# A change to a kernel

A Trainium2 kernel in raw Bass. Each change is traced through the code before it is run; then its result is given, and at the end why.

## The inputs

From the reference program:

~~~python
D_MODEL = 1024
BATCH = 1
SEQ = 512
DEPTH = 1
MEM_LEN = 256
RET_HEADS = 4
RET_HEAD_DIM = 128
RET_WIDTH = RET_HEADS * RET_HEAD_DIM
DIFF_HEADS = 4
DIFF_HALF_DIM = 64
DIFF_V_DIM = 2 * DIFF_HALF_DIM
DIFF_WIDTH = DIFF_HEADS * DIFF_V_DIM
MIX_WIDTH = RET_WIDTH + DIFF_WIDTH
IN_COLS = 4 * RET_WIDTH + 3 * DIFF_WIDTH
MEM_HEADS = 4
MEM_HEAD_DIM = D_MODEL // MEM_HEADS
D_FF = 2816
CHUNK = 128
Q_BLOCK = 128
EPS = 1e-6
NEG_BIG = -1e30
NEG_INF = -1e30
BIG = 1e30
NSA_HEADS = 16
NSA_GROUPS = 4
NSA_HPG = NSA_HEADS // NSA_GROUPS
NSA_DH = 64
NSA_SCALE = NSA_DH ** -0.5
CMP_BLOCK = 32
CMP_STRIDE = 16
CMP_HIDDEN = 128
SEL_BLOCK = 64
SEL_TOPK = 16
N_LOCAL_FORCED = 2
WINDOW = 512
SEL_QBLOCK = 32
WIN_QBLOCK = 128
ML_HEADS = 4
ML_DH = 128
ML_CHUNK = 64
CONV_WIDTH = 4
MEM_DH = 128
MEM_SCALE = MEM_DH ** -0.5
D_FF_2 = -(-8 * D_MODEL // (3 * 256)) * 256
N_BRANCH = 3
NSA_Q = NSA_HEADS * NSA_DH
NSA_KV = NSA_GROUPS * NSA_DH
ML_W = ML_HEADS * ML_DH
def setup_inputs(seed=0):
    out = dict(first_inputs(seed))
    for name, value in second_inputs(seed + 1).items():
        if name != "x":
            out[name + "_2"] = value
    return out
def setup_inputs(seed=0):
    import zlib
    import numpy as np
    out = dict(_drawn_inputs(seed))
    spreads = {}
    factors = {'norm_ffn1': 3.304,
     'ret_norm': 5.545,
     'diff_q_norm': 4.184,
     'diff_k_norm': 4.155,
     'diff_norm': 3.497,
     'norm_mem_q': 8.0,
     'norm_mem_kv': 8.0,
     'mem_q_norm': 8.0,
     'mem_k_norm': 8.0,
     'norm_ffn2': 6.054,
     'cmp_pe_k_2': 64.0,
     'ml_conv_b_2': 28.545,
     'g_mem_2': 5.377,
     'cmp_w1_k_2': 5.018,
     'cmp_w2_k_2': 5.064,
     'cmp_pe_v_2': 8.0,
     'ml_head_g_2': 8.0}
    for name, (base, spread) in spreads.items():
        noise = np.random.default_rng([zlib.crc32(name.encode()), seed]).standard_normal(out[name].shape)
        drawn = base * np.exp(spread * noise) if base else spread * noise
        out[name] = __import__('jax').numpy.asarray(drawn.astype(out[name].dtype))
    for name, factor in factors.items():
        out[name] = (out[name] * factor).astype(out[name].dtype)
    return out
~~~

## The kernel

This version passes the check below. Parts that the changes do not touch are left out, as marked.

~~~python
from contextlib import ExitStack, contextmanager
import numpy as np
import concourse.bass as bass
from concourse import mybir
F32 = mybir.dt.float32
F32R = mybir.dt.float32r
ACT = mybir.ActivationFunctionType
ALU = mybir.AluOpType
AX = mybir.AxisListType
P = 128
D = 1024
T = 512
# ... lines 13 to 20 left out
HEADS = 4
# ... lines 22 to 26 left out
RING = 4
# ... lines 28 to 50 left out
FFN_UP = dict(products=4, splits=4, highs=4, free0=2, free1=2)
DOWN = len(CHUNKS) * KD
FFN_DOWN = dict(products=DOWN, splits=DOWN, highs=DOWN, hhis=KF, hlos=KF, squares=KD, sums=KD,
                **{f"free{b}": 1 for b in range(8)})
OUT_X = dict(products=8, splits=8, highs=8, hhis=KD, hlos=KD, xs=8, squares=8, sums=8)
OUT_Z = dict(products=8, splits=8, highs=8, hhis=KD, hlos=KD, free0=4, free1=4, squares=8, sums=8)
# ... lines 57 to 59 left out
MIX = dict(products=36, splits=36, highs=36, free0=8, free1=8, free2=7, free3=2, free4=25, free5=25, free6=17, free7=9,
# ... lines 61 to 65 left out
MEM1 = dict(products=6, splits=2, highs=2, free0=2, free1=1, free2=1, stats=2, free3=2, sqs=2, rcp=2, rinv=2,
# ... lines 67 to 69 left out
CMP = dict(products=4, splits=4, highs=4, free0=2, free1=2, dve=2, acts=2, stats=2, free3=2, turned=2, free6=2)
NP = NJ // 2
NSA = dict(products=4, splits=4, highs=4, free0=1, free1=1, free2=1, free3=1 + NP, heads=1, twins=1,
# ... lines 73 to 76 left out
ML = dict(products=4, splits=4, highs=4, free0=2, free1=1, free2=1, heads=1, dve=15, convs=2, exps=4, scores=4, free4=2,
          free5=2, outs=1, turned=1, free6=1, free7=1, sqs=1, stats=1, free3=1, rcp=1, rinv=1, cats=1)
MEM2 = dict(products=3, splits=1, highs=1, free0=1, free1=1, free2=1, scores=4, free4=2, free5=2, negmax=4, exps=4,
            dve=4, probs=4, turned=4, free6=4, outs=1, free7=1)
MERGE = dict(products=6, splits=3, highs=3, free0=3, free1=3, dve=2)
# ... lines 82 to 90 left out
def slots_used(panels):
    return panels if panels <= SLOTS else RING
# ... lines 93 to 99 left out
    def at(self, name, more=0):
        value = self.base.get(name, 0) + more
        if self.turn is not None and self.events.get(name, 0):
            value = self.turn * self.events[name] + value
        return value
# ... lines 105 to 117 left out
def build(nc, xT, memT, mem2T, par, con, tab, headtab, w8, w7, w4, gatew, cmpw1, cmpw2, outT):
    with ExitStack() as ctx:
# ... lines 120 to 133 left out
        slot = [sb(f"slot{s}", KD, P) for s in range(RING)]
# ... lines 135 to 242 left out
        highs = sem("panel_high_parts")
        splits = sem("panels_split")
# ... lines 245 to 248 left out
        def _(sp):
# ... lines 250 to 252 left out
            before = RING
            for phase, (turns, events, ktiles) in enumerate(STREAM):
# ... lines 255 to 257 left out
                if events is MIX:
                    at = panel[8]
                    for p in range(36):
                        sp.wait_ge(products, n.at("products", p + 1 - RING))
                        dst, i, d = slot[p % RING][:, :, :], (p - 8) // 5, (p - 8) % 5
# ... lines 263 to 272 left out
                        sp.dma_start(dst, src).then_inc(loaded[p % RING], 16)
                    panel[8] += 36
                    before = RING
# ... lines 276 to 289 left out
                        sp.dma_start(slot[s][:, 0:k, :], src).then_inc(loaded[s], 16)
                for k in per:
                    panel[k] += per[k] * (turns - first)
                before = c
            n.past(ADD_Z_LAST)
            done = TOTAL["xs"] - KD
            for k in range(KD):
                sp.wait_ge(xs, done + k + 1)
                sp.dma_start(outT[k], x[:, k, :]).then_inc(stored, 16)
            sp.wait_ge(stored, 16 * KD)
        @block.gpsimd
        def _(pool):
            n = Counts()
            for z in (pc[:, :, :], nought):
                last = pool.memset(z, 0.0)
            last.then_inc(zeros_set, 1)
            def clear_sum(stat):
                pool.wait_ge(stats, n.at("stats", stat))
                pool.memset(ssum[:, :], 0.0).then_inc(cleared, 1)
            def add_square(k, parity, width=T):
                pool.wait_ge(squares, n.at("squares", k + 1))
                pool.wait_ge(sums, n.at("sums", k))
                pool.tensor_tensor(ssum[:, 0:width], ssum[:, 0:width], sq[:, parity, 0:width],
                                   ALU.add).then_inc(sums, 1)
            def sum_tiles(stat, width=T):
                clear_sum(stat)
                pool.wait_ge(cleared, n.at("cleared", 1))
                for k in range(KD):
                    add_square(k, k % 2, width)
            def split(nth, j, product=None, kt=KD, load=1):
                if product != "act":
                    pool.wait_ge(loaded[j], 16 * n.at(f"loads{j}", load))
                    pool.wait_ge(products, n.at("products", product))
                w, (high, low) = slot[j][:, 0:kt, :], (parts[nth % 2][:, c, 0:kt, :] for c in range(2))
                if product != "act":
                    pool.tensor_tensor(high, w, nought.unsqueeze(2).to_broadcast([P, KD, P]), ALU.add).then_inc(highs, 1)
                pool.wait_ge(highs, n.at("highs", nth + 1))
                pool.tensor_tensor(low, w, high.bitcast(F32), ALU.subtract).then_inc(splits, 1)
            def split_turns(turns, events, panels, last=None, between=None):
                with n.turns(pool, turns, events) as i:
                    for nth, j in enumerate(panels):
                        split(nth, j, "act" if last is None else last[nth] if nth < 2 else panels[nth - 2] + 1)
                        if nth == 1 and between is not None:
                            between(i)
            def cleared_before_turns():
                clear_sum(0)
                n.past(CLEAR)
                pool.wait_ge(cleared, n.at("cleared"))
            def ffn(memory=False):
                if memory:
                    for j in range(4):
                        if j == 2:
                            sum_tiles(0, M)
                            n.past(SQUARES)
                        split(j, j, "act")
                    n.past(FFN_UP)
                split_turns(KF // 2 - memory, FFN_UP, range(4))
                if memory:
                    n.past(MEM_NORM)
                for q in range(DOWN):
                    if q == 2:
                        cleared_before_turns()
                    split(q, q % RING, "act", CHUNKS[q // KD])
                    if q >= DOWN - 6:
                        add_square(q - DOWN + 6, q % 2)
                for k in range(6, KD):
                    add_square(k, k % 2)
                n.past(FFN_DOWN)
            def out_product(events):
                cleared_before_turns()
                for q in range(KD):
                    split(q, q % RING, "act")
                    if q >= 2:
                        add_square(q - 2, q % 2)
                for k in range(KD - 2, KD):
                    add_square(k, k % 2)
                n.past(events)
            sum_tiles(0)
            n.past(SQUARES)
            n.past(NORM)
# ... lines 370 to 376 stand in the diff
            clear_sum(0)
            pool.wait_ge(cleared, n.at("cleared", 1))
            for p in range(30, 36):
                split(p, p % RING, "act")
                add_square(p - 30, p % 2)
            for k in range(KD - 2, KD):
                add_square(k, k % 2)
            n.past(MIX)
            n.past(NORM)
            split_turns(HEADS, MEM1, (2, 3), (-3, -2))
            out_product(OUT_X)
            n.past(NORM)
            ffn(True)
            sum_tiles(1)
            n.past(RESCALE)
            n.past(NORM)
            n.past(GATES)
            for j in range(4):
                split(j, j, j - 1 if j >= 2 else 0)
            n.past(CMP)
            pool.wait_ge(free[3], n.at("free3"))
            pool.wait_ge(free[6], n.at("free6"))
            def group_gates(i):
                pool.wait_ge(outs, n.at("outs"))
                pool.wait_ge(probs, n.at("probs"))
                pool.wait_ge(acts, n.at("acts"))
                pool.tensor_copy(kc2[:, :], kc_all.rearrange("p (g b) -> p g b", g=GROUPS)[:, bass.ds(i, 1), :].rearrange("p a b -> p (a b)"))
                pool.tensor_copy(vb[:, :, :].rearrange("p a b -> p (a b)"),
                                 vb_all[:, bass.ds(i, 1), :].rearrange("p a b -> p (a b)"))
                pool.tensor_copy(ggate[:, :, :], gates[:, :, bass.ds(i * 12, 12)]).then_inc(heads, 1)
            split_turns(GROUPS, NSA, range(4), (-1, 0), group_gates)
            n.past(SPREAD)
            split_turns(HEADS, ML, range(4), (0, 0))
            with n.turns(pool, HEADS, MEM2):
                split(0, 0, -1)
            split_turns(KD, MERGE, (0, 2, 4))
            out_product(OUT_Z)
            sum_tiles(1)
            n.past(ADD_Z)
            n.past(NORM)
            ffn()
        @block.tensor
        def _(pe):
            n = Counts()
            def panel(j, out, moving, stationary_tokens=False, k0=0, ks_=KD, start=True, stop=True, load=1):
                pe.wait_ge(loaded[j], 16 * n.at(f"loads{j}", load))
                if stationary_tokens:
                    for t in range(moving.shape[2] // P):
                        for k in range(ks_):
                            mm = pe.matmul(out(t), moving[:, k, t * P:(t + 1) * P], slot[j][:, k, :],
                                           start=(k == 0), stop=(k == ks_ - 1))
                else:
                    for k in range(ks_):
                        mm = pe.matmul(out, slot[j][:, k, :], moving[:, k0 + k, :],
                                       start=(start and k == 0), stop=(stop and k == ks_ - 1))
                mm.then_inc(products, 1)
            def h_panel(nth, out, stationary_tokens=False, ready=None, between=None, moving=(hhi, hlo),
                        kt=KD, start=True, stop=True):
                high, low = (parts[nth % 2][:, c, :, :] for c in range(2))
                mhi, mlo = moving
                pe.wait_ge(splits, n.at("splits", nth + 1))
                if stationary_tokens:
                    for t in range(TT):
                        tokens = slice(t * P, (t + 1) * P)
                        if t >= 1 and between is not None:
                            between(t)
                        for k in range(KD):
                            pe.matmul(out(t), mhi[:, k, tokens], high[:, k, :], start=(k == 0), stop=False)
                            pe.matmul(out(t), mhi[:, k, tokens], low[:, k, :], start=False, stop=False)
                            mm = pe.matmul(out(t), mlo[:, k, tokens], high[:, k, :], start=False, stop=(k == KD - 1))
                else:
                    for k in range(kt):
                        if ready is not None:
                            pe.wait_ge(hhis, ready - kt + k + 1)
                        pe.matmul(out, high[:, k, :], mhi[:, k, :], start=(start and k == 0), stop=False)
                        pe.matmul(out, low[:, k, :], mhi[:, k, :], start=False, stop=False)
                    if between is not None:
                        between()
                    for k in range(kt):
                        if ready is not None:
# ... lines 457 to 532 left out
            def values(p, banks, ready=None):
                q, (high, low) = p % 4, (parts[p % 2][:, c, :, :] for c in range(2))
                pe.wait_ge(splits, n.at("splits", p + 1))
# ... lines 536 to 555 left out
            def dense(p, a, b):
                out, (high, low) = bank[(p - 8) % 3][:, :], (parts[p % 2][:, c, :, :] for c in range(2))
                if a == 0:
                    pe.wait_ge(splits, n.at("splits", p + 1))
# ... lines 560 to 630 left out
            for i in range(HEADS):
                q, k, rq, rk, rg = range(8 + 5 * i, 13 + 5 * i)
# ... lines 633 to 667 left out
                dense(rq, 0, 5)
                column_sums(NORM_K[i], halves)
                dense(rq, 5, 11)
                spread(NORM_K[i], 2)
                dense(rq, 11, 17)
                paired_scores(i, 0)
                dense(rq, 17, 24)
                paired_scores(i, 1)
                dense(rk, 0, 8)
                paired_scores(i, 2)
                dense(rk, 8, 11)
                turn_row(i, 0)
                dense(rk, 11, 19)
                paired_scores(i, 3)
                dense(rk, 19, 22)
                turn_row(i, 1)
                dense(rk, 22, 24)
                dense(rg, 0, 8)
                turn_row(i, 2)
                dense(rg, 8, 18)
                turn_row(i, 3)
                dense(rg, 18, 23)
                paired_out(i)
                dense(rg, 23, 24)
            def late(p, a, b, low_parts=False):
                out, (high, low) = bank[(p - 8) % 3][:, :], (parts[p % 2][:, c, :, :] for c in range(2))
                if a == 0 and not low_parts:
                    pe.wait_ge(splits, n.at("splits", p + 1))
# ... lines 696 to 994 left out
        def _(act):
# ... lines 996 to 1015 left out
            def high_part(nth, j, product, load=1, kt=KD):
                act.wait_ge(loaded[j], 16 * n.at(f"loads{j}", load))
                if product is not None:
                    act.wait_ge(products, n.at("products", product))
                act.activation(parts[nth % 2][:, 0, 0:kt, :], slot[j][:, 0:kt, :], ACT.Copy).then_inc(highs, 1)
            def out_product(source, written, count, events, square_of):
                for q in range(2):
                    high_part(q, q, 0)
# ... lines 1024 to 1026 left out
                for q in range(2, KD):
                    high_part(q, q % RING, q - 1, load=1 + q // RING)
# ... lines 1029 to 1039 left out
            def norm(ffn=False):
                if ffn:
                    for u in range(2):
                        high_part(u, u, u - RING if n.base.get("products", 0) else None)
# ... lines 1044 to 1048 left out
            def ffn_up():
                for part in EARLY:
                    last = part == EARLY[-1]
                    with n.turns(act, part[0], FFN_UP):
                        for u in range(2):
                            if u == 0:
                                high_part(2, 2, 1)
                            elif not last:
                                high_part(4, 0, 3, load=2)
# ... lines 1058 to 1060 left out
                            if u == 0:
                                high_part(3, 3, 2)
                            elif not last:
                                high_part(5, 1, 4, load=2)
                    act.wait_ge(free[1], n.at("free1"))
                    for k in part[1]:
                        act.activation(stores[0][0][:, k, :], hid[:, k, :], ACT.Copy).then_inc(hhis, 1)
            def x_square_down(m):
                act.wait_ge(free[m], n.at(f"free{m}", 1))
                square(m, m % 2, x[:, m, :])
            def z_square_down(m):
                act.wait_ge(products, n.at("products", DOWN - KD + m + 1))
                square(m, m % 2, bank[m][:, :])
                copy(big8[:, m, :], bank[m][:, :], m)
            def ffn_down(square_of, memory=False):
                def hidden_highs(c, since=0, until=None):
                    k0 = sum(CHUNKS[:c])
                    for k in range(since, until or CHUNKS[c]):
                        act.activation(stores[c % 2][0][:, k, :], hid[:, k0 + k, :], ACT.Copy).then_inc(hhis, 1)
                high_part(0, 0, -1, kt=CHUNKS[0])
                high_part(1, 1, 0, kt=CHUNKS[0])
                n.past(CLEAR)
                for q in range(2, DOWN):
                    high_part(q, q % RING, q - 1, load=1 + q // RING, kt=CHUNKS[q // KD])
                    if q == 2 and memory:
                        root(0)
                        n.past(MEM_NORM)
                    if q == 3:
                        act.wait_ge(free[1], n.at("free1"))
                        hidden_highs(1, 0, 4)
                    if q == 4:
                        hidden_highs(1, 4)
                    if q == KD + 2:
                        hidden_highs(2)
                    if q == 2 * KD + 2:
                        hidden_highs(3)
                    if q >= DOWN - 6:
                        square_of(q - DOWN + 6)
                for k in range(6, KD):
                    square_of(k)
                n.past(FFN_DOWN)
            def ffn_of_memory(loads):
                act.wait_ge(mem_loaded, 16 * loads)
                for k in range(KD):
                    square(k, k % 2, memh[:, k, :])
                n.past(SQUARES)
                ffn_up()
                ffn_down(x_square_down, memory=True)
            def exponential(k, width):
                act.wait_ge(negmaxs, n.at("negmax", k + 1))
                act.activation(ex[:, k % 3, 0:width], sc[:, k % 2, 0:width], ACT.Exp, bias=negmax[:, k % 2:k % 2 + 1],
                               accum_out=esum[:, k % 3:k % 3 + 1]).then_inc(exps, 1)
            def place_turned(k, i, blocks):
                act.wait_ge(turned, n.at("turned", k + 1))
                copy(PT[:, 0:blocks, i * P:(i + 1) * P],
                     bank[6][:, 0:blocks * P].rearrange("p (a b) -> p a b", a=blocks), 6)
            act.wait_ge(x_loaded, 16)
            for k in range(KD):
                square(k, k % 2, x[:, k, :], first=True)
            n.past(SQUARES)
            norm(ffn=True)
            ffn_of_memory(1)
            norm()
            def head_squares(v, b, out, gain):
                if v >= 2:
                    act.wait_ge(stats, n.at("stats", v))
                act.activation(sqh[:, v % 2, :], bank[b][:, :], ACT.Square).then_inc(sqs, 1)
                copy(out, bank[b][:, :], b, gain)
            def head_root(v, w=1):
                act.wait_ge(rcp, n.at("rcp", v + 1))
                if w == 2:
                    act.activation(rinv[:, :].rearrange("p (a b) -> p a b", b=64),
                                   ms[:, 0:8].unsqueeze(2).to_broadcast([P, 8, 64]), ACT.Sqrt).then_inc(rinvs, 1)
                else:
                    act.activation(root_ms[:, 0:4], ms[:, 0:4], ACT.Sqrt).then_inc(rinvs, 1)
            def row_exponentials(i, row):
                act.wait_ge(negmaxs, n.at("negmax", 4 * i + row + 1))
                for m in range(2):
                    a, width = 2 * (row % 2) + m, (row + 1) * P
                    act.activation(exm[a][:, 0:width], scm[a][:, 0:width], ACT.Exp, bias=negmax4[:, a:a + 1],
                                   accum_out=esum[:, a:a + 1]).then_inc(exps, 1)
            def load_decay(i):
                act.dma_start(decay, headtab[i]).then_inc(decays, 16)
            def load_slope(i):
# ... lines 1145 to 1150 stand in the diff
            act.wait_ge(dves, n.at("dve", 2))
            act.wait_ge(stats, n.at("stats", 1))
            act.activation(le, bank[3][:, 0:2], ACT.Exp).then_inc(free[3], 1)
            act.wait_ge(products, n.at("products", 8))
            for t in range(TT):
                copy(vd[:, t, :], bank[4 + t][:, :], 4 + t)
            for i in range(HEADS):
                q, k, rq, rk, rg = range(8 + 5 * i, 13 + 5 * i)
                if i >= 1:
# ... lines 1160 to 1170 stand in the diff
                    load_decay(i)
                    head_squares(NORM_R[i - 1], 7, hid[:, i - 1, :], params[:, C_RET:C_RET + 1])
# ... lines 1173 to 1184 stand in the diff
                row_exponentials(i, 2)
# ... lines 1186 to 1191 stand in the diff
                place_turned(4 * i + 2, 2, 3)
                place_turned(4 * i + 3, 3, 4)
            i = HEADS - 1
            rg = 12 + 5 * i
            act.wait_ge(outs, n.at("outs", 2 * i + 1))
            head_squares(NORM_D[i], 7, hid[:, i + HEADS, :], dn_gain)
            act.wait_ge(products, n.at("products", rg + 1))
            act.wait_ge(cats, n.at("cats", i))
            act.activation(silu[:, 0, :], bank[(rg - 8) % 3][:, :], ACT.Silu).then_inc(free[(rg - 8) % 3], 1)
            high_tile(0)
            head_root(NORM_D[i])
            for k in LATE[1:]:
                high_tile(k)
            act.wait_ge(outs, n.at("outs", 2 * i + 2))
            head_squares(NORM_R[i], 7, hid[:, i, :], params[:, C_RET:C_RET + 1])
            head_root(NORM_R[i])
            act.wait_ge(normed, n.at("normed", NORM_D[i] + 1))
            high_tile(7)
            act.wait_ge(cats, n.at("cats", HEADS))
            high_tile(3)
            for p in range(30, 36):
                high_part(p, p % RING, p - 1, load=1 + p // RING)
                x_square(p - 30)
            for k in range(KD - 2, KD):
                x_square(k)
            n.past(MIX)
            norm()
            with n.turns(act, HEADS, MEM1) as i:
                act.wait_ge(products, n.at("products", 2))
                act.wait_ge(stats, n.at("stats"))
                act.activation(sqh[:, 0, :], bank[0][:, :], ACT.Square).then_inc(sqs, 1)
                root(0)
                for c in range(2):
                    act.wait_ge(products, n.at("products", c + 3))
                    act.wait_ge(stats, n.at("stats", 1))
                    mm = act.activation(sqh[:, c, :], bank[1 + c][:, :], ACT.Square)
                mm.then_inc(sqs, 1)
                root(1)
                act.wait_ge(products, n.at("products", 6))
                copy(vs[:, :], bank[0][:, :], 0)
                for s in range(TT + 2):
                    if s < TT:
                        exponential(s, M)
                    if s >= 2:
                        place_turned(s - 2, s - 2, MT)
                for c in range(2):
                    act.wait_ge(outs, n.at("outs", c + 1))
                    copy(hid[:, bass.ds(i * 2 + c, 1), :].rearrange("p a t -> p (a t)"), bank[7][:, :], 7)
            act.dma_start(memh[:, :, :], mem2T).then_inc(mem_loaded, 16)
            n.past(CLEAR)
            out_product(hid, free[7], n.at("free7"), OUT_X, x_square)
            norm(ffn=True)
            ffn_of_memory(2)
            act.wait_ge(products, n.at("products"))
            act.dma_start(w1c[:, :, :], cmpw1).then_inc(cmp_loaded, 16)
            root(0)
            for k in range(KD):
                act.wait_ge(xs, n.at("xs", k + 1))
                square(k, k % 2, x[:, k, :])
            n.past(RESCALE)
            norm()
            act.wait_ge(outs, n.at("outs", 1))
            copy(gate_rows, bank[7][0:GATE_COLS, :], 7)
            act.wait_ge(gates_made, 1)
            g4 = bank[2][:, 0:TT * GATE_COLS].rearrange("p (t c) -> p t c", t=TT)
            act.activation(gates[:, :, :], g4[:, :, 0:48], ACT.Sigmoid).then_inc(acts, 1)
            act.wait_ge(free[2], n.at("free2", 1))
            act.activation(lf[:, 3, :, :], ifp[:, :, 4:8], ACT.Abs).then_inc(acts, 1)
            act.wait_ge(acts, 2)
            act.activation(lf[:, 3, :, :], lf[:, 3, :, :], ACT.Exp, scale=-1.0).then_inc(acts, 1)
            act.wait_ge(acts, 3)
            act.activation(lf[:, 3, :, :], lf[:, 3, :, :], ACT.Ln, bias=1.0).then_inc(acts, 1)
            def place_group(g):
                act.wait_ge(products, n.at("products", g + 1))
                copy(kvc[:, g, :], bank[g % 2][:, :], g % 2)
            for g in (0, 1):
                place_group(g)
            act.wait_ge(free[3], n.at("free3", 1))
            act.activation(rows[0:4, 3, :], rows[0:4, 2, :], ACT.Exp, scale=-1.0).then_inc(acts, 1)
            n.past(GATES)
# ... lines 1272 to 1376 left out
            high_part(0, 0, -1)
            for last in (False, True):
                with n.turns(act, 1 if last else KD - 1, MERGE):
                    high_part(1, 2, -3)
                    for j in range(3):
                        if j == 1:
                            high_part(2, 4, 1)
                        if j == 2 and not last:
                            high_part(0, 0, 5, load=2)
# ... lines 1386 to 1850 left out
    I = {k: _np.asarray(v) for k, v in inputs.items()}
# ... lines 1852 to 1941 left out
~~~

## The check

Each version is built for the chip and then run in the instruction-level simulator with its race detector on. The run must end, and the outputs must be finite and agree with the reference within bounds. A version can fail by a data race, a semaphore race, a deadlock, NaN or inf, wrong values, a read of memory that it has not written, or a refusal by the build. The simulator fills memory that was never written with NaN and refuses most reads of bytes that still belong to an earlier tile. The race detector takes semaphore waits and drains, with what follows from them, as order. Queue order serves between TensorE's matmuls and transposes, except in the row-tile case below; on another engine it does not order a compute instruction's write after an earlier compute instruction's read, whatever the distance. It also counts as data races, when nothing orders them, two engines on one PSUM bank and 32-partition quadrant, reads included; two matmuls from different row tiles of one tiling mode into one bank and quadrant; and two Pool instructions in which different Q7 cores both read or both write the same 16 partitions, the cores being counted from each operand's start partition. A wait on an engine's compute instruction covers its earlier compute instructions. Most reads of SBUF or PSUM bytes last written under another tensor's name are refused, padding included.

## Change 1, to the kernel above

~~~diff
--- before.py
+++ after.py
@@ -370,7 +370,7 @@
             ffn(True)
             n.past(NORM)
             for p in range(30):
-                split(p, p % RING, p - 1, load=1 + p // RING)
+                split(p, p % RING, "act" if 10 <= p < 28 else p - 1, load=1 + p // RING)
             for a, k in enumerate(LATE[3:]):
                 pool.wait_ge(hhis, n.at("hhis", LATE.index(k) + 1))
                 pool.tensor_tensor(hlo[:, k, :], hid[:, k, :], hhi[:, k, :].bitcast(F32), ALU.subtract).then_inc(plows, 1)
@@ -1145,6 +1145,10 @@
                 act.dma_start(strip, headtab[HEADS + i]).then_inc(strips, 16)
             def high_tile(k):
                 act.activation(hhi[:, k, :], hid[:, k, :], ACT.Copy).then_inc(hhis, 1)
+            def dense_high(p):
+                if p == 10:
+                    act.wait_ge(splits, n.at("splits", p))
+                high_part(p, p % RING, p - 1, load=1 + p // RING)
             act.wait_ge(products, n.at("products"))
             load_slope(0)
             load_decay(0)
@@ -1160,11 +1164,13 @@
                     act.wait_ge(products, n.at("products", rg - 5 + 1))
                     act.wait_ge(cats, n.at("cats", i - 1))
                     copy(silu[:, 0, :], bank[(rg - 5 - 8) % 3][:, :], (rg - 5 - 8) % 3)
+                    dense_high(k)
                     act.wait_ge(outs, n.at("outs", 2 * (i - 1) + 1))
                     head_squares(NORM_D[i - 1], 7, hid[:, i - 1 + HEADS, :], dn_gain)
                     head_root(NORM_D[i - 1])
                 act.wait_ge(products, n.at("products", q + 1))
                 head_squares(NORM_Q[i], (q - 8) % 3, qs[:, 0, :], params[:, C_DQ:C_DQ + 1])
+                dense_high(rq)
                 head_root(NORM_Q[i], 2)
                 if i >= 1:
                     act.wait_ge(outs, n.at("outs", 2 * (i - 1) + 2))
@@ -1173,12 +1179,14 @@
                     head_root(NORM_R[i - 1])
                 act.wait_ge(products, n.at("products", k + 1))
                 head_squares(NORM_K[i], (k - 8) % 3, ks[:, 0, :], params[:, C_DK:C_DK + 1])
+                dense_high(rk)
                 head_root(NORM_K[i], 2)
                 if i >= 1:
                     act.wait_ge(free[(rg - 5 - 8) % 3], n.at(f"free{(rg - 5 - 8) % 3}", 1 + (rg - 5 - 8) // 3 + 1))
                     act.activation(silu[:, 0, :], silu[:, 0, :], ACT.Silu).then_inc(gated, 1)
                 act.wait_ge(products, n.at("products", rq + 1))
                 copy(qs[:, 1, :], bank[(rq - 8) % 3][:, :], (rq - 8) % 3)
+                dense_high(rg)
                 row_exponentials(i, 0)
                 row_exponentials(i, 1)
                 place_turned(4 * i, 0, 1)
@@ -1186,6 +1194,8 @@
                 place_turned(4 * i + 1, 1, 2)
                 act.wait_ge(products, n.at("products", rk + 1))
                 copy(ks[:, 1, :], bank[(rk - 8) % 3][:, :], (rk - 8) % 3)
+                if i + 1 < HEADS:
+                    dense_high(rk + 2)
                 row_exponentials(i, 3)
                 if i + 1 < HEADS:
                     load_slope(i + 1)
~~~

### Trace

1. Hunks in order.
   - Pool loop `for p in range(30)`: for 10 ≤ p < 28, `split` gets `"act"`. That drops its `loaded` and `products` waits and its high write.
   - `dense_high(p)` is defined: a `splits` wait at p = 10 only, then `high_part` into `parts[p % 2][:, 0]`, reading `slot[p % 4]` and incrementing `highs`.
   - Calls follow for k (only i ≥ 1) and rq, then for rk and rg, then for `rk + 2` (only i < 3).

2. Does each panel get exactly one high part? With `q, k, rq, rk, rg = range(8 + 5 * i, 13 + 5 * i)`: i=0 gives 10, 11, 12, 13. i=1 gives 14, 15, 16, 17, 18. i=2 gives 19 to 23. i=3 gives 24, 25, 26, 27. That is 10..27, ascending, once each. Pool makes 0..9 and 28, 29, and 30..35 were already ScalarE's. The total stays `highs=36`.

3. Can a `highs` wait be met by the wrong engine's increment? Pool's wait for panel 9 is `highs` ≥ 10. ScalarE's first increment follows `act.wait_ge(splits, n.at("splits", p))` with p = 10, and the tenth split is issued after that wait. So Pool's ten increments come first. At the other end, split(27) waits `highs` ≥ 28, which needs ScalarE's increment for 27, before Pool increments for 28. In between only ScalarE increments. `splits` is raised by Pool alone. The 29-to-30 handover is outside the changed range, and its deciding PE lines are partly left out.

4. `parts` reuse, p = 10: ScalarE waits `products` ≥ 9, so panel 8 is finished. Panel 8's matmuls waited `splits` ≥ 9, after Pool's high and low of panel 8, so the overwrite of `parts[0][:, 0]` is ordered. p = 11 waits 10, covering panel 9 in `parts[1]`. p = 18 waits 17, covering 16. p = 27 waits 26, covering 25. Pool's write of low for p has no products wait of its own, but `highs` ≥ p+1 comes from an instruction behind ScalarE's wait, so the order carries over. Panel 28 on Pool waits `products` ≥ 27, covering 26, whose high ScalarE wrote.

5. `slot` reads: p = 10 uses slot 2, load 3, `loaded[2]` ≥ 48; p = 27 uses slot 3, load 7. Pool's low reads the same slot after `highs`, hence after the load. The next DMA waits `n.at("products", p + 1 - RING)`, and that panel's matmuls wait on `splits`, which follows both readers. The slot cannot be refilled early.

6. Is the operand legal? `high_part` is SBUF to SBUF on ScalarE with `ACT.Copy`, the form already used for 30..35. The destination region is the one Pool's `nought` add wrote.

7. Does ScalarE's queue now close a cycle with PE, i = 0? dense_high(10) waits `products` 9, already waited for by q+1 = 9, and `splits` 10, which needs only `products` 8 on Pool. dense_high(11) waits 10, the value of k+1. It precedes `head_root(NORM_K)`, which PE serves in `dense(rq, ...)`; rq's splits are available from dense_high(10). dense_high(12) follows the wait for 11. dense_high(13) follows the wait for 12, and panel 13's load needs `products` 10. `row_exponentials(i, 3)` sits behind it, while PE needs that only in `turn_row(i, 3)` at rg step 18; rg has its high from dense_high(12). No cycle.

8. Middle trip, i = 2: dense_high(18) ran at i = 1, so q can run. dense_high(19) waits `products` 18, already waited as rg-5+1 = 18, but stands behind `cats` ≥ 1. Could `cats` 1 need panel 19? The `gated` increment for head 0 was issued by ScalarE at i = 1, and `head_root(NORM_R[0])` too. Both precede this point, and visible PE rq..rg work has no spread of R. The VectorE lines that raise `cats` are left out; nothing printed ties them to panel 19. dense_high(20) comes after the D norm of head 1 and q's squares, before `NORM_R[1]`'s. The D root depends on column sums in left-out lines 633–667, which stand before `dense(rq, 0, 5)` in PE's queue. Whether they lie before or after k does not matter, since k's high is already issued.

9. Last trip, i = 3: 24..27 are issued, with `if i + 1 < HEADS` stopping 28. Pool then takes 28 after `products` 27, which PE reaches with rg = 27 still to do. ScalarE's later waits for `products` rg+1 = 28 are fed by split(27).

10. Weighing: counts, buffers and the first handover all close. The riskiest new access is Pool's unguarded low write into `parts`, closed by `pool.wait_ge(highs, n.at("highs", nth + 1))` behind ScalarE's products wait. The remaining doubt is a cycle through the unseen VectorE and PE lines around `cats`, D and R norms. The forecast is a pass.

Verdict before the run: it passes the check (chance of passing: 85 in 100).

### Result

The version passed the check. It also gave the right result on a Trainium2 chip.

## Why change 1 passed

A near version failed with a semaphore race:

~~~text
SemaphoreRace: Activation (I-8209) increments semaphore 154:panel_high_parts from 86 to 87 and is not ordered after Pool (I-1074)'s wait for it >= 86, which can be met by Pool (I-1072) (incremented it to 86) and also by this update: on hardware the wait may pass after either.
~~~

From that version to this one:

~~~diff
--- before.py
+++ after.py
@@ -1147,4 +1147,6 @@
                 act.activation(hhi[:, k, :], hid[:, k, :], ACT.Copy).then_inc(hhis, 1)
             def dense_high(p):
+                if p == 10:
+                    act.wait_ge(splits, n.at("splits", p))
                 high_part(p, p % RING, p - 1, load=1 + p // RING)
             act.wait_ge(products, n.at("products"))
~~~

The weak place is the change of writer on `highs`. Pool makes the high parts of panels 0 to 9 and ScalarE starts at p = 10, both raising one semaphore. For panel 9, Pool runs `pool.wait_ge(highs, n.at("highs", nth + 1))`, a wait for ten increments. In `high_part(10)`, ScalarE's `products` wait for 9 proves only that panel 8 is multiplied. Pool may still be writing panel 9's high part, so ScalarE's increment could stand in for it.

The near version's message shows this. Pool's wait is for >= 86. I-1072 brought the count to 86, and Activation's I-8209 brings it to 87 with no order after the wait. With 86 as the tenth increment, the base is 76, so these are likely panels 9 and 10.

The only differing lines are `if p == 10:` and `act.wait_ge(splits, n.at("splits", p))`. The tenth `splits` increment comes from the low-part subtract, issued behind that `highs` wait, so ScalarE's increment now follows it. The rule, that a wait met by one increment must not also be meetable, in its place, by another that is not ordered after the wait, comes from the message.

Going back, panel 28 on Pool stands behind split(27)'s own `highs` wait, so that handover needs no extra line. The passing simulator run and the separate chip run are both reported.

The trace in hindsight. The forecast was right. Step 3 decided it: it put the tenth split behind Pool's wait and ScalarE's first increment behind the tenth split, which is the order whose absence the near version reports.

Step 10 ranks Pool's low write as the riskiest access, while the run of the near version points to the handover already closed in step 3. Step 8 rested on left-out VectorE and PE lines around `cats` and the norms, and step 3 left the 29-to-30 handover partly to such lines. The pass settles both doubts for this version: no cycle and no semaphore race there.

To carry over. When a run of increments on one semaphore moves to another engine, check at each handover that the new engine's first increment is ordered, for every wait on that semaphore that the old engine's increments are meant to meet, after the wait or after the increments that the wait counts, as well as after the data it needs.
